# A change to a kernel

A Trainium2 kernel in raw Bass. Each change is traced through the code before it is run; then its result is given, and at the end why.

## The inputs

From the reference program:

~~~python
D_MODEL = 2048
BATCH = 1
SEQ = 512
DEPTH = 1
DEC_BATCH = 8
DEC_SEQ = 4
PAST_LEN = 4096
PAGE_SIZE = 128
D_MIX = D_MODEL
D_A = D_MIX // 2
D_B = D_MIX - D_A
HEAD_A = 64
H_A = D_A // HEAD_A
R_W = D_A // 16
R_A = D_A // 16
R_G = D_A // 8
C_A = 3 * D_A + R_W + R_A + R_G
C_TOT = C_A + 2 * D_B
RWKV_SPLITS = (D_A, 2 * D_A, 3 * D_A, 3 * D_A + R_W, 3 * D_A + R_W + R_A)
N_LRU_BLOCKS = 16
LRU_BW = D_B // N_LRU_BLOCKS
CONV_W = 4
C_LRU = 8.0
P_HEADS = 8
N_KEYS = 128
N_EXPERTS = N_KEYS * N_KEYS
TOPK = 16
D_Q = 256
D_QH = D_Q // 2
PEER_BLOCK = 128
LN_EPS = 1e-5
GN_EPS = 64e-5
ALPHA = (2 * DEPTH) ** 0.25
BETA = (8 * DEPTH) ** -0.25
kernel_name = 'hymba_rwkv7_rglru_peer_decoder_step'
~~~

The reference program's inputs, by name, type and shape:

~~~text
x_prompt: float32 [1, 512, 2048]
x_sample: float32 [8, 4, 2048]
c_prompt: float32 [1, 2048]
c_sample: float32 [8, 2048]
state_shift: float32 [1, 8, 2048]
state_wkv: float32 [1, 8, 16, 64, 64]
state_lru: float32 [1, 8, 1024]
state_conv: float32 [1, 8, 3, 1024]
w_ada: float32 [1, 2048, 12288]
b_ada: float32 [1, 12288]
w_in: float32 [1, 2048, 5376]
mu_shift: float32 [1, 3328]
w0: float32 [1, 1024]
w_w2: float32 [1, 64, 1024]
a0: float32 [1, 1024]
w_a2: float32 [1, 64, 1024]
w_g2: float32 [1, 128, 1024]
k_k: float32 [1, 1024]
k_a: float32 [1, 1024]
r_k: float32 [1, 16, 64]
lnx_w: float32 [1, 1024]
lnx_b: float32 [1, 1024]
conv_w: float32 [1, 4, 1024]
conv_b: float32 [1, 1024]
w_gate_a: float32 [1, 16, 64, 64]
b_gate_a: float32 [1, 1024]
w_gate_i: float32 [1, 16, 64, 64]
b_gate_i: float32 [1, 1024]
lru_lambda: float32 [1, 1024]
w_out: float32 [1, 2048, 2048]
ln1_w: float32 [1, 2048]
ln1_b: float32 [1, 2048]
w_q: float32 [1, 2048, 2048]
sub_keys: float32 [1, 2, 128, 128]
peer_u: float32 [1, 16384, 2048]
peer_v: float32 [1, 16384, 2048]
ln2_w: float32 [1, 2048]
ln2_b: float32 [1, 2048]
~~~

## The kernel

This version passes the check below. Parts that the changes do not touch are left out, as marked.

~~~python
import concourse.bass as bass
from concourse import mybir
from concourse.alu_op_type import AluOpType as ALU
from contextlib import ExitStack
F32 = mybir.dt.float32
F32R = mybir.dt.float32r
U32 = mybir.dt.uint32
I32 = mybir.dt.int32
ACT = mybir.ActivationFunctionType
AX = mybir.AxisListType
P = 128
D = 2048
KT = D // P
SEQ = 512
NB, NS = 8, 4
T = SEQ + NB * NS
# ... lines 17 to 30 left out
NK = 128
HEADS, TOPK = 8, 16
JG = 8
NG = NK // JG
TD = 384
NR4 = NB * NS
# ... lines 37 to 42 left out
ALPHA = 2.0 ** 0.25
# ... lines 44 to 68 left out
def bcast(ap, axis, n):
    v = ap.unsqueeze(axis)
    shape = list(v.shape)
    shape[axis] = n
    return v.broadcast_to(shape)
class Mem:
    used = []
    def __init__(self, nc, stack, tag):
        self.nc, self.stack, self.tag = nc, stack, tag
    def sb(self, name, shape, dt=F32):
        return self.stack.enter_context(self.nc.sbuf_tensor(f"{self.tag}_{name}", shape, dt))
    def sem(self, name):
        s = self.stack.enter_context(self.nc.semaphore(f"{self.tag}_{name}"))
        Mem.used.append(s)
        return s
    def sems(self, name, n):
        return [self.sem(f"{name}{i}") for i in range(n)]
def run(phase, nc, io, g):
    with ExitStack() as stack:
        Mem.used = []
# ... lines 89 to 94 left out
def phase_ada(nc, io, g, stack):
    m = Mem(nc, stack, "ada")
    PS, RING, HT, MOD, PARAM, CS, BADA = (g[x] for x in ("PS", "RING", "HT", "MOD", "PARAM", "CS", "BADA"))
    IDENT, SEL = g["IDENT"], g["SEL"]
    XT = m.sb("XT", [P, KT, T])
# ... lines 100 to 103 left out
    c_in, x_in, b_in, out_sem = m.sem("c_in"), m.sem("x_in"), m.sem("b_in"), m.sem("out")
    w_in = m.sems("w_in", 4)
    (tile_done, sig_ready, cs_ready, bank_free, rows_ready, turned, turned_free, ident_ready, h_ready) = (m.sem(x) for x in (
        "tile_done sig_ready cs_ready bank_free rows_ready turned turned_free ident_ready h_ready").split())
    with nc.Block() as block:
        @block.sync
        def _(sp):
# ... lines 111 to 114 left out
            sp.dma_start(XT[:], io["xT"]).then_inc(x_in, 16)
            sp.dma_start(SHT[:], io["shiftT"]).then_inc(x_in, 16)
            sp.dma_start(PARAM[:], io["par"]).then_inc(x_in, 16)
# ... lines 118 to 125 left out
        def _(act):
# ... lines 127 to 129 left out
            act.sem_inc(bank_free, 2)
            with act.Fori(0, ADA_H // 8) as i:
                for b in range(2):
                    act.wait_ge(tile_done, 8 * i + 4 * b + 4)
                    nc.scalar.activation(MR[:, b, :], PS[:, b, :], ACT.Copy).then_inc(rows_ready, 1)
                    act.drain().then_inc(bank_free, 1)
# ... lines 136 to 148 left out
        def _(pe):
            def group(i, b):
                pe.wait_ge(bank_free, 2 * i + b + 1)
# ... lines 152 to 177 left out
        def _(dve):
# ... lines 179 to 182 left out
            dve.wait_ge(x_in, 48)
            nc.vector.tensor_copy(HT[:, :, SEQ:TP].rearrange("p k (b s) -> p k b s", s=NS + 1)[:, :, :, 0], SHT[:])
            with dve.Fori(0, ADA_H // 8) as i:
                for b in range(2):
                    dve.wait_ge(turned, 2 * i + b + 1)
                    at = bass.ds(8 * i + 4 * b, 4)
                    nc.vector.tensor_tensor(MOD[:, at, :], PS[:, 2 + b, 0:36].rearrange("p (c b) -> p c b", b=9),
                                            bcast(BADA[:, at], 2, 9), ALU.add).then_inc(turned_free, 1)
# ... lines 191 to 197 left out
            xs = XT[:, :, SEQ:T].rearrange("p k (b s) -> p k b s", s=NS)
# ... lines 199 to 203 left out
            nc.vector.tensor_copy(SHO[:, :, 1:9],
                                  HT[:, :, SEQ:TP].rearrange("p k (b s) -> p k b s", s=NS + 1)[:, :, :, NS]).then_inc(h_ready, 1)
def phase_lru(nc, io, g, stack):
    m = Mem(nc, stack, "lru")
    PS, RING, HT, PARAM, LR = g["PS"], g["RING"], g["HT"], g["PARAM"], g["LR"]
    IDENT, BD, MASK, LM, SM, EPSG = (g[x] for x in ("IDENT", "BD", "MASK", "LM", "SM", "EPSG"))
# ... lines 210 to 225 left out
    st_in, out_sem, y_out = m.sem("st_in"), m.sem("out"), g["LRU_OUT"]
    w_in = m.sems("w_in", 4)
    wg_in = m.sems("wg_in", 2)
# ... lines 229 to 231 left out
    (slot_used, wg_used, lr_mm, lr_ev, lr_shift, px_done, pg_done, px_free, pg_free, xp_ready, xc_ready,
     gates_done, gates_free, sig_ready, a_ready, q_ready, s_ready, ge_ready, tile_done, y_ready, iota_ready,
     sp_a, sp_b, sp_c) = (m.sem(x) for x in names)
    y_free, cleared = m.sem("y_free"), m.sem("cleared")
    N0 = 24
    with nc.Block() as block:
        def load_gates(sp, i, slot):
            for blk in range(2):
                rows = slice(64 * blk, 64 * blk + 64)
                sp.dma_start(WG[rows, slot, :, rows], io["w_gate"][i][rows]).then_inc(wg_in[slot], 16)
        @block.sync
        def _(sp):
# ... lines 244 to 249 left out
            sp.wait_ge(cleared, 1)
# ... lines 251 to 314 left out
        def _(act):
            act.wait_ge(cleared, 1)
            for k in range(2):
                act.wait_ge(lr_mm, k + 1)
                nc.scalar.activation(halves(PT[:, k, 1:W1]), PS[:, 2 * k:2 * k + 2, 0:TPH], ACT.Copy).then_inc(lr_ev, 1)
# ... lines 320 to 326 left out
            nc.scalar.activation(SPL[:, 1], SPL[:, 0], ACT.Exp, scale=-1.0).then_inc(sp_b, 1)
            act.wait_ge(sp_a, 2)
            nc.scalar.activation(SPL[:, 3], SPL[:, 2], ACT.Ln).then_inc(sp_b, 1)
            def x_branch(i, par):
# ... lines 331 to 333 left out
                nc.scalar.activation(XP[:, par, 3 + SEQ:].rearrange("p (b s) -> p b s", s=7)[:, :, 3:7],
                                     samples5(PS[:, 1, PB:TPH]), ACT.Copy).then_inc(xp_ready, 1)
# ... lines 336 to 344 left out
            def tile(i, par, last=False):
# ... lines 346 to 352 left out
                nc.scalar.activation(TT[:], RG[:], ACT.Tanh, scale=g["SP8"][:, 0, bass.ds(i, 1)]).then_inc(a_ready, 1)
                nc.scalar.activation(AA[:], RG[:], ACT.Exp, scale=g["SP8"][:, 1, bass.ds(i, 1)]).then_inc(a_ready, 1)
# ... lines 355 to 368 left out
        def _(pool):
# ... lines 370 to 373 left out
            with pool.Fori(0, 8) as i:
                pool.wait_ge(y_ready, i + 1)
                pool.dma_start(io["mix"][8 + i], YB[:]).then_inc(y_out, 16)
                pool.wait_ge(y_out, 16 * i + 16)
                pool.sem_inc(y_free, 1)
        @block.vector
        def _(dve):
# ... lines 381 to 389 left out
            dve.drain().then_inc(cleared, 1)
# ... lines 391 to 449 left out
            def tile(i, par):
# ... lines 451 to 468 left out
                dve.wait_ge(a_ready, 2 * i + 1)
# ... lines 470 to 480 left out
                dve.wait_ge(a_ready, 2 * i + 2)
# ... lines 482 to 502 left out
def phase_rwkv(nc, io, g, stack):
    m = Mem(nc, stack, "rw")
    PS, RING, HT, PARAM, LR = g["PS"], g["RING"], g["HT"], g["PARAM"], g["LR"]
    IDENT, BD, MASK, LM, SM, EPSG = (g[x] for x in ("IDENT", "BD", "MASK", "LM", "SM", "EPSG"))
    MOD, CS, BADA, SEL = g["MOD"], g["CS"], g["BADA"], g["SEL"]
# ... lines 508 to 531 left out
    w_in = m.sems("w_in", 3)
    wlr_in = m.sem("wlr_in")
    si_in, so_out, sp_out, y_out = (g[x] for x in ("SI_IN", "SO_OUT", "SP_OUT", "RW_OUT"))
    MR = m.sb("MR", [P, 3 * P])
    ada_in, ada_used, mr_ready, turned, mod_read = (m.sem(x) for x in "ada_in ada_used mr_ready turned mod_read".split())
    (cleared, slot_used, proj_done, proj_ev, gk_free, banks_idle, act_rows, rows_used, sq_ready, ss_done, ss_ready,
# ... lines 538 to 540 left out
     sd_ready, post_done, mix_free, so_ready, so_free, sp_ready, sp_free) = (m.sem(x) for x in (
# ... lines 542 to 548 left out
    LEVELS = (5, 5, 2)
# ... lines 550 to 561 left out
    with nc.Block() as block:
# ... lines 563 to 614 left out
        def evacuate(act, i):
            A = nc.scalar.activation
            w0, a0 = (PARAM[:, bass.ds(i + PAR[n], 1)] for n in ("w0", "a0"))
            for which in range(6):
# ... lines 619 to 625 left out
                else:
                    A(dst, src, ACT.Copy).then_inc(proj_ev, 1)
            act.drain()
            A(WD[:, 1:W1], WD[:, 1:W1], ACT.Exp, scale=-EXP_HALF).then_inc(rows_in, 1)
# ... lines 630 to 652 left out
        def pe_step(pe, i, step):
# ... lines 654 to 681 left out
            last = LEVELS[step] - 1
# ... lines 683 to 721 left out
            for x in range(2):
                pe.wait_ge(x_ready, 2 * u + (x + 1))
                pe.wait_ge(t_ready, n0 + (2 * last + x + 1))
# ... lines 725 to 807 left out
        def act_step(act, i, step):
# ... lines 809 to 815 left out
            for x in range(2):
                act.wait_ge(x_done, 2 * u + (x + 1))
                A(AXX[:, 2 * x:2 * x + 2, 1, :], PS[:, 4 + x, 0:P].rearrange("p (h c) -> p h c", h=2),
                  ACT.Copy).then_inc(x_ready, 1)
            for lv in range(1, LEVELS[step]):
                for x in range(2):
                    act.wait_ge(z_done, per_level(i, step, 0) + (2 * lv + x + 1))
                    A(ZS[:, 2 * x:2 * x + 2], PS[:, 2 * x, 0:256].rearrange("p (h c) -> p h c", h=2),
                      ACT.Copy).then_inc(z_ready, 1)
            for x in range(2):
                act.wait_ge(aw_done, 2 * u + (x + 1))
                A(AW[:, x].rearrange("p k h c -> p h k c"),
                  PS[:, 4 + x, 0:256].rearrange("p (h k c) -> p h k c", h=2, k=2), ACT.Copy).then_inc(aw_ready, 1)
            act.wait_ge(ada_used, ADA_PAIR * i + (3 * step + MODS[step]))
            A(MR[:, 0:P * MODS[step]], PS[:, 6, 0:P * MODS[step]], ACT.Copy).then_inc(mr_ready, 1)
            if step:
                act.wait_ge(yt_ready, u)
            for x in range(2):
                act.wait_ge(r2_ready, 2 * u + (x + 1))
                A(Y0[:, x], PS[:, 4 + x, 384:512], ACT.Copy).then_inc(y0_ready, 1)
        @block.scalar
        def _(act):
            A = nc.scalar.activation
            act.wait_ge(cleared, 1)
            evacuate(act, 0)
            def pair(i, ahead):
                act.wait_ge(act_rows, i + 1)
                A(SQ[:, 1:W1], KX[:, 1:W1], ACT.Square, scale=PARAM[:, bass.ds(i + PAR["k_k"], 1)]).then_inc(sq_ready, 1)
# ... lines 844 to 853 left out
                A(SQ[:, 0:T], YC[:], ACT.Square).then_inc(ysq_ready, 1)
# ... lines 855 to 861 left out
        def _(pool):
            G = nc.gpsimd
            pool.wait_ge(cleared, 1)
# ... lines 865 to 869 left out
            def pair(i, ahead):
# ... lines 871 to 908 left out
                pool.dma_start(io["mix"][i], YT[:]).then_inc(y_out, 16)
                pool.wait_ge(y_out, 16 * i + 16)
# ... lines 911 to 914 left out
        def prep(dve, i):
# ... lines 916 to 932 left out
            dve.wait_ge(ss_done, i + 1)
# ... lines 934 to 969 left out
        def dve_step(dve, i, step):
# ... lines 971 to 986 left out
            last = LEVELS[step] - 1
# ... lines 988 to 1041 left out
        def dve_modulation(dve, i, step):
# ... lines 1043 to 1045 left out
            nc.vector.tensor_tensor(MOD[:, at, :], PS[:, 6, 3 * P:3 * P + 9 * n].rearrange("p (c b) -> p c b", b=9),
                                    bcast(BADA[:, at], 2, 9), ALU.add).then_inc(mod_read, 1)
# ... lines 1048 to 1080 left out
        def _(dve):
# ... lines 1082 to 1086 left out
            dve.drain().then_inc(cleared, 1)
# ... lines 1088 to 1101 left out
class Norm:
    def __init__(self, nc, m, g, X, wname, bname):
# ... lines 1104 to 1107 left out
        (self.ones_ready, self.mean_done, self.xc_ready, self.sq_ready, self.sq_used, self.sd_ready, self.scaled,
         self.normed) = (m.sem("n_" + x) for x in (
# ... lines 1110 to 1113 left out
    def mean(self, pe, x_ready, kt, first, last):
        pe.wait_ge(x_ready, kt + 1)
        for half in range(2):
            mm = self.nc.tensor.matmul(self.g["PS"][:, 4 + half, 0:TH], self.ONES[:],
                                       self.X[:, bass.ds(kt, 1), TH * half:TH * half + TH].rearrange("p k t -> p (k t)"),
                                       start=first, stop=last)
# ... lines 1120 to 1122 left out
        for kt in range(KT):
            pe.wait_ge(self.sq_ready, kt + 1)
            for half in range(2):
                mm = self.nc.tensor.matmul(self.g["PS"][:, 6 + half, 0:TH], self.ONES[:],
                                           self.SQ[:, kt % 2, TH * half:TH * half + TH],
                                           start=(kt == 0), stop=(kt == KT - 1))
# ... lines 1129 to 1131 left out
        for kt in range(KT):
# ... lines 1133 to 1139 left out
        for kt in range(KT):
# ... lines 1141 to 1143 left out
    def vector(self, dve):
        V, PARAM = self.nc.vector, self.g["PARAM"]
        dve.wait_ge(self.mean_done, 1)
        V.tensor_copy(self.MN[:, 0].rearrange("p (h n) -> p h n", h=2), self.g["PS"][:, 4:6, 0:TH])
        dve.drain()
        for kt in range(KT):
# ... lines 1150 to 1153 left out
        for kt in range(KT):
# ... lines 1155 to 1157 left out
def phase_out(nc, io, g, stack):
    m = Mem(nc, stack, "out")
    PS, MOD, XT, IDENT, XS, XR = g["PS"], g["MOD"], g["XT"], g["IDENT"], g["XS"], g["XR"]
# ... lines 1161 to 1165 left out
    w_in, mix_in = g["W_IN"], m.sems("mix_in", 4)
    (x_in, tile_done, x_ready, bank_free, mh_ready, ml_ready, hi_ready, lo_ready, h2_ready, h2_high, h2_low, xs_done,
     x_out) = (m.sem(x) for x in (
        "x_in tile_done x_ready bank_free mh_ready ml_ready hi_ready lo_ready h2_ready h2_high h2_low xs_done "
        "x_out").split())
    with nc.Block() as block:
        @block.sync
        def _(sp):
# ... lines 1174 to 1182 left out
            sp.dma_start(XT[:], io["xT"]).then_inc(x_in, 16)
            with sp.Fori(0, 7) as i:
                for k in range(2):
                    sp.wait_ge(lo_ready, 2 * i + k + 1)
                    sp.dma_start(WR[:, k, :], io["w_out"][2 * i + (k + 2)]).then_inc(w_in[k], 16)
            for k in range(2):
                sp.wait_ge(lo_ready, KT - 1 + k)
                sp.dma_start(WR[:, k, :], io["w_q"][k]).then_inc(w_in[k], 16)
            for q in range(4):
                sp.wait_ge(norm.normed, 4 * q + 4)
                sp.dma_start(io["x1"][:, 4 * q:4 * q + 4, :], XT[:, 4 * q:4 * q + 4, :]).then_inc(x_out, 16)
            sp.wait_ge(x_out, 64)
        @block.tensor
        def _(pe):
            def tile(i, k, first=False):
                pe.wait_ge(bank_free, 4 * i + k + 1)
                pe.wait_ge(lo_ready, 4 * i + k + 1)
# ... lines 1200 to 1227 left out
        def _(act):
            A = nc.scalar.activation
            def high(k):
                A(r32(WH[:, k % 2]), WR[:, k % 2], ACT.Copy).then_inc(hi_ready, 1)
            act.wait_ge(w_in[0], 16)
            high(0)
            for q in range(4):
                act.wait_ge(mix_in[q], 16)
                A(r32(MH[:, 4 * q:4 * q + 4]), MIX[:, q % 2], ACT.Copy).then_inc(mh_ready, 1)
# ... lines 1237 to 1244 left out
            for kt in range(KT):
                act.wait_ge(h2_ready, kt + 1)
                A(r32(MH[:, kt]), TMP[:, kt % 4], ACT.Copy).then_inc(h2_high, 1)
# ... lines 1248 to 1257 left out
        def _(dve):
            V = nc.vector
            dve.sem_inc(bank_free, 2)
            norm.start(dve)
            def low(i, k):
                dve.wait_ge(hi_ready, 4 * i + k + 1)
                V.tensor_tensor(r32(WL[:, k % 2]), WR[:, k % 2], WH[:, k % 2], ALU.subtract).then_inc(lo_ready, 1)
# ... lines 1265 to 1270 left out
            dve.wait_ge(x_in, 16)
            def group(i, last):
                for k in range(4):
                    ct = 4 * i + k
                    tmp = TMP[:, k % 2]
                    ps = PS[:, 2 * (k % 2):2 * (k % 2) + 2, :]
                    gate = MOD[:, bass.ds(ct + 2 * KT, 1), :].rearrange("p c b -> p (c b)")
# ... lines 1278 to 1282 left out
                    dve.drain().then_inc(bank_free, 1)
                    x = XT[:, bass.ds(ct, 1), :].rearrange("p c t -> p (c t)")
                    V.scalar_tensor_tensor(x, x, ALPHA, tmp, ALU.mult, ALU.add).then_inc(x_ready, 1)
                    if not (last and k >= 2):
# ... lines 1287 to 1292 left out
            for kt in range(KT):
# ... lines 1294 to 1297 left out
                scale, shift = MOD[:, 4 * KT + kt], MOD[:, 3 * KT + kt]
                dve.wait_ge(norm.normed, kt + 1)
                V.tensor_scalar(tmp[:, 0:SEQ], XT[:, kt, 0:SEQ], scale[:, 0:1], shift[:, 0:1], ALU.mult, ALU.add)
                V.tensor_tensor(samples4(tmp[:, SEQ:T]), samples4(XT[:, kt, SEQ:T]), bcast(scale[:, 1:9], 2, NS), ALU.mult)
                dve.drain()
                V.tensor_tensor(samples4(tmp[:, SEQ:T]), samples4(tmp[:, SEQ:T]), bcast(shift[:, 1:9], 2, NS), ALU.add)
                dve.drain().then_inc(h2_ready, 1)
GATE_BATCH = 4
GATES = TD // GATE_BATCH
# ... lines 1307 to 1309 left out
def dots_of(n):
    each = NK - UA
    return range(PICKS * (n - UA) // each, PICKS * (n - UA + 1) // each)
def phase_up(nc, io, g, stack):
    m = Mem(nc, stack, "up")
    PS, IDENT, XS, XR, CF, EI = (g[x] for x in ("PS", "IDENT", "XS", "XR", "CF", "EI"))
    WR, WH, WL, HH, HL = (g[x] for x in ("WR", "WH", "WL", "HH", "HL"))
    ZB = m.sb("ZB", [P, 2, TD])
    RT = m.sb("RT", [P, 3, TD])
    EG = m.sb("EG", [P, NT, 3, P])
    ZS = m.sb("ZS", [P, PICKS])
    IOTA = m.sb("IOTA", [P, NK])
    with ExitStack() as early:
        r = Mem(nc, early, "rt")
        KEYS = r.sb("KEYS", [P, 2, NK])
        QT = r.sb("QT", [P, 2, NT * P])
        SC = r.sb("SC", [P, 4, 2, NT, NK])
# ... lines 1327 to 1338 left out
    OH = m.sb("OH", [P, 2, 2, GATE_BATCH, NK])
    STG = m.sb("STG", [P, 2, NG, 16, JG])
    UR = m.sb("UR", [P, DOT_RING, D])
    w_in, w_base = g["W_IN"], 8 * KT
    (keys_in, used, bank_free, q_ready, sc_done, sc_free, sc_ready, iota_ready, ex_in, ex_ready, eg_ready, rt_ready,
     rt_read, hi_ready, lo_pool, lo_dve, oh_ready, tab_done, tab_free, ur_free,
     dots_done, zs_ready) = (m.sem(x) for x in (
        "keys_in used bank_free q_ready sc_done sc_free sc_ready iota_ready ex_in ex_ready eg_ready rt_ready "
        "rt_read hi_ready lo_pool lo_dve oh_ready tab_done tab_free ur_free "
        "dots_done zs_ready").split())
    z_out, stored, u_in = m.sems("z_out", 2), m.sems("stored", 2), g["U_GOT"]
    NP = NQ + UA
    with nc.Block() as block:
        @block.sync
        def _(sp):
# ... lines 1354 to 1359 left out
            for i in range(2, NQ + NK):
                free(i - 2)
                sp.dma_start(WR[:, i % 2, :], io["w_q"][i] if i < NQ else io["peer_u"][i - NQ]).then_inc(w_in[i % 2], 16)
            for i in range(2):
                free(NQ + NK - 2 + i)
                sp.dma_start(WR[:, i % 2, :], io["peer_v"][i]).then_inc(w_in[i % 2], 16)
        @block.tensor
        def _(pe):
            def query(i):
                pe.wait_ge(bank_free, i + 1)
# ... lines 1370 to 1375 left out
                mm.then_inc(used, 1)
# ... lines 1377 to 1383 left out
            def u_tile(par, lo_sem, lo_value, free_value):
                pe.wait_ge(bank_free, free_value)
                pe.wait_ge(lo_sem, lo_value)
                for kt in range(KT):
                    at = slice(P * kt, P * kt + P)
                    mm = product(nc, PS[:, 2 * par, 0:TD], WH[:, par, at], WL[:, par, at],
                                 HH[:, kt, 0:TD], HL[:, kt, 0:TD], kt == 0, kt == KT - 1)
                mm.then_inc(used, 1)
            def tables(slot, oh, value, free_value):
                pe.wait_ge(tab_free, free_value)
                pe.wait_ge(oh_ready, value)
                for q in range(GATE_BATCH):
                    mm = nc.tensor.matmul(PS[:, 4 + slot, NK * q:NK * q + NK], OH[:, oh, 0, q, :], OH[:, oh, 1, q, :],
# ... lines 1397 to 1409 left out
            for t in range(TD // P):
                for j in range(3):
                    mm = nc.tensor.transpose(PS[:, 4 + t, P * j:P * j + P], EG[:, t, j, :], IDENT[:])
# ... lines 1413 to 1417 left out
            with pe.Fori(0, (NK - UA - GATES) // 8) as it:
# ... lines 1419 to 1421 left out
        def _(act):
            A = nc.scalar.activation
            gd = io["gd"].rearrange("g p t j -> p g t j")
            act.sem_inc(bank_free, 2)
            act.sem_inc(sc_ready, 1)
            def high(i):
                act.wait_ge(w_in[i % 2], w_base + 16 * (i // 2) + 16)
                A(r32(WH[:, i % 2]), WR[:, i % 2], ACT.Copy).then_inc(hi_ready, 1)
            def scores(i):
# ... lines 1431 to 1434 left out
                A(SC[:, head % 4, half, 0:4, :].rearrange("p t k -> p (t k)"), PS[:, 4 + 2 * half, :], ACT.Copy)
                A(SC[:, head % 4, half, 4, :], PS[:, 5 + 2 * half, 0:P], ACT.Copy)
                act.drain().then_inc(sc_ready, 1)
            def gates(b):
# ... lines 1439 to 1442 left out
                A(STG[:, half].rearrange("p g t j -> p t g j")[:, GATE_BATCH * (b % 4):GATE_BATCH * (b % 4) + GATE_BATCH],
                  PS[:, 4 + b % 4, :].rearrange("p (t g j) -> p t g j", t=GATE_BATCH, g=NG), ACT.Copy).then_inc(tab_free, 1)
                if b % 4 == 3:
                    act.wait_ge(tab_free, 4 + b + 1)
                    act.dma_start(gd[:, :, 16 * (b // 4):16 * (b // 4) + 16, :].rearrange("p g t j -> p g (t j)"),
# ... lines 1448 to 1450 left out
            for i in range(NQ):
                act.wait_ge(used, i + 1)
                A(QT[:, i % 2, 0:TH], PS[:, 2 * (i % 2), 0:TH], ACT.Copy)
                A(QT[:, i % 2, TH:SEQ], PS[:, 2 * (i % 2) + 1, 0:SEQ - TH], ACT.Copy)
                A(QT[:, i % 2, SEQ:SEQ + P].rearrange("p (r t) -> p r t", r=REP),
                  bcast(PS[:, 2 * (i % 2) + 1, SEQ - TH:TH], 1, REP), ACT.Copy).then_inc(q_ready, 1)
                act.drain().then_inc(bank_free, 1)
# ... lines 1458 to 1461 left out
            for n in range(NK):
                act.wait_ge(used, NQ + n + 1)
                if n >= 2:
                    act.wait_ge(z_out[n % 2], 16 * (n // 2))
                A(ZB[:, n % 2], PS[:, 2 * (n % 2), 0:TD], ACT.Gelu_apprx_tanh).then_inc(bank_free, 1)
                if n < NK - 2:
                    high(NQ + n + 2)
                act.wait_ge(bank_free, 2 + NQ + n + 1)
# ... lines 1470 to 1473 left out
                if n == UA - 1:
                    for t in range(TD // P):
                        act.wait_ge(rt_ready, t + 1)
                        A(RT[:, :, P * t:P * t + P], PS[:, 4 + t, 0:3 * P].rearrange("p (j t) -> p j t", j=3),
                          ACT.Copy).then_inc(rt_read, 1)
# ... lines 1479 to 1483 left out
            for half in range(2):
                act.wait_ge(stored[half], 16 * (GATES // 8))
                act.wait_ge(z_out[half], 16 * (NK // 2))
        @block.gpsimd
        def _(pool):
            nc.gpsimd.iota(IO16[:], [[1, TOPK]], base=0, channel_multiplier=0,
                           allow_small_or_imprecise_dtypes=True)
            nc.gpsimd.iota(IOTA[:], [[1, NK]], base=0, channel_multiplier=0,
                           allow_small_or_imprecise_dtypes=True).then_inc(iota_ready, 1)
            for i in range(NP):
                pool.wait_ge(hi_ready, i + 1)
# ... lines 1495 to 1504 left out
        def _(dve):
# ... lines 1506 to 1519 left out
            for h in range(HEADS):
# ... lines 1521 to 1525 left out
                V.tensor_tensor(CA[:], bcast(VV[:, 0], 3, TOPK), bcast(VV[:, 1], 2, TOPK), ALU.add)
# ... lines 1527 to 1537 left out
                for j in range(2):
                    V.tensor_tensor(EQ[:, j], bcast(HF[:, j], 3, TOPK), bcast(bcast(IO16[:], 1, TOPK), 1, NT),
                                    ALU.is_equal)
                dve.drain()
                for j in range(2):
                    V.tensor_tensor(EQ[:, j], EQ[:, j], bcast(IF[:, j], 2, TOPK), ALU.mult)
# ... lines 1544 to 1547 left out
            V.scalar_tensor_tensor(EI[:, 0:P], EG[:, 3, 0, :], float(NK), EG[:, 3, 1, :], ALU.mult, ALU.add)
            for r in range(REP):
                rows = slice(NR4 * r, NR4 * r + NR4)
                V.scalar_tensor_tensor(EI[rows, P:PICKS], EG[rows, 4, 0, r:P:REP], float(NK), EG[rows, 4, 1, r:P:REP],
# ... lines 1552 to 1554 left out
            dve.drain()
            V.tensor_tensor(SV[:], SV[:], bcast(SM1[:], 3, TOPK), ALU.subtract)
            dve.drain().then_inc(ex_in, 1)
            dve.wait_ge(ex_ready, 1)
            V.tensor_reduce(SM1[:], SV[:], AX.X, ALU.add)
            dve.drain()
            V.reciprocal(SM1[:], SM1[:])
            dve.drain()
            V.tensor_tensor(EG[:, :, 2, :].rearrange("p t (h k) -> p t h k", h=HEADS), SV[:], bcast(SM1[:], 3, TOPK),
                            ALU.mult)
            dve.drain().then_inc(eg_ready, 1)
            def low(i):
                dve.wait_ge(hi_ready, i + 1)
                V.tensor_tensor(r32(WL[:, i % 2]), WR[:, i % 2], WH[:, i % 2], ALU.subtract).then_inc(lo_dve, 1)
            def one_hot(b):
                if b >= 2:
                    dve.wait_ge(tab_done, b - 1)
                for q in range(GATE_BATCH):
                    t = GATE_BATCH * b + q
                    V.tensor_scalar(OH[:, b % 2, 0, q, :], IOTA[:], RT[:, 0, t:t + 1], RT[:, 2, t:t + 1],
                                    ALU.is_equal, ALU.mult)
                V.tensor_tensor(OH[:, b % 2, 1], bcast(IOTA[:], 1, GATE_BATCH),
                                bcast(RT[:, 1, GATE_BATCH * b:GATE_BATCH * b + GATE_BATCH], 2, NK), ALU.is_equal)
                dve.drain().then_inc(oh_ready, 1)
            def dot(j):
                dve.wait_ge(u_in[j % DOT_RING], 16 * (j // DOT_RING) + 16)
                row = UR[:, j % DOT_RING, :]
                V.scalar_tensor_tensor(row, row, 1.0, (XS if j < P else XR)[:], ALU.mult, ALU.mult,
                                       accum_out=ZS[:, j:j + 1])
                dve.drain().then_inc(ur_free, 1)
            for n in range(UA, NK):
                low(NQ + n)
                if n == UA:
                    dve.wait_ge(rt_read, TD // P)
                for b in batches_of(n):
                    one_hot(b)
                for j in dots_of(n):
                    dot(j)
            dve.drain().then_inc(dots_done, 1)
            dve.wait_ge(zs_ready, 1)
            V.tensor_tensor(CF[:, 0:P], ZS[:, 0:P], EG[:, 3, 2, :], ALU.mult)
            for r in range(REP):
# ... lines 1597 to 1642 stand in the diff
                pe.wait_ge(lo_ready, 16 * gi + (8 * par + c + 1))
                for ct in range(2):
                    pe.wait_ge(bank_free, 32 * gi + (16 * par + 2 * c + ct + 1))
                    for j in range(JG):
                        if c == 0 and ct == 0:
                            pe.wait_ge(bl_ready, 16 * gi + (8 * par + j + 1))
                        at = slice(2 * P * j + P * ct, 2 * P * j + P * ct + P)
                        mm = product(nc, PS[:, (2 * c + ct) % 8, 0:TD], WH[:, c % 2, at], WL[:, c % 2, at],
                                     BH[:, par, j, :], BL[:, par, j, :], j == 0, j == JG - 1)
                    mm.then_inc(ya_ready if ct == 0 else used, 1)
            with pe.Fori(0, NG // 2) as gi:
                for par in range(2):
                    for c in range(8):
                        v_tile(gi, par, c)
        @block.scalar
        def _(act):
            A = nc.scalar.activation
            act.sem_inc(bank_free, 8)
            def high(v):
                act.wait_ge(w_in[v % 2], w_base + 16 * (v // 2) + 16)
                A(r32(WH[:, v % 2]), WR[:, v % 2], ACT.Copy).then_inc(hi_ready, 1)
            def split(a):
                act.wait_ge(a_ready, a + 1)
                A(r32(BH[:, (a // JG) % 2, a % JG, :]), AF[:, a % 2], ACT.Copy).then_inc(bh_ready, 1)
            high(0)
# ... lines 1668 to 1681 stand in the diff
                if j >= ROW_RING:
                    pool.wait_ge(vr_free, j - ROW_RING + 1)
                pool.indirect_dma_start(VR[:, j % ROW_RING, :], None, io["v_rows"],
                                        bass.IndirectOffsetOnAxis(EI[:, j:j + 1], 0)).then_inc(v_in[j % ROW_RING], 16)
            for k in range(ROW_RING):
                pool.wait_ge(v_in[k], 16 * len(range(k, PICKS, ROW_RING)))
        @block.vector
        def _(dve):
            V = nc.vector
            def low(v):
                dve.wait_ge(hi_ready, v + 1)
# ... lines 1693 to 1703 stand in the diff
                dve.wait_ge(bh_ready, a + 1)
                V.tensor_tensor(r32(BL[:, (a // JG) % 2, a % JG, :]), AF[:, a % 2], BH[:, (a // JG) % 2, a % JG, :],
                                ALU.subtract).then_inc(bl_ready, 1)
            def collect(v):
                c = v % 8
                for ct in range(2):
                    if ct == 0:
# ... lines 1711 to 1742 stand in the diff
    MOD, XT, YA, YS, YR, PS, IDENT = (g[x] for x in ("MOD", "XT", "YA", "YS", "YR", "PS", "IDENT"))
# ... lines 1744 to 1777 stand in the diff
            V = nc.vector
            for r in range(REP):
                rows = slice(NR4 * r, NR4 * r + NR4)
# ... lines 1781 to 1797 stand in the diff
        def _(sp):
            for q in range(4):
                sp.dma_start(XT[:, 4 * q:4 * q + 4, :], io["x1"][:, 4 * q:4 * q + 4, :]).then_inc(x_in[q], 16)
            for q in range(4):
                sp.wait_ge(norm.normed, 4 * q + 4)
                sp.dma_start(io["y"][:, 4 * q:4 * q + 4, :], XT[:, 4 * q:4 * q + 4, :]).then_inc(y_out, 16)
            sp.wait_ge(y_out, 64)
def phase_rest(nc, io, g):
    with ExitStack() as tail:
        m = Mem(nc, tail, "tail")
        g.update({
            "WR": m.sb("WR", [P, 2, D]), "WH": m.sb("WH", [P, 2, D]), "WL": m.sb("WL", [P, 2, D]),
            "CF": m.sb("CF", [P, PICKS]), "EI": m.sb("EI", [P, PICKS], U32),
        })
        g["W_IN"] = m.sems("w_in", 2)
        with ExitStack() as first:
            f = Mem(nc, first, "first")
            g.update({"HH": f.sb("HH", [P, KT, T]), "HL": f.sb("HL", [P, KT, T]), "XS": f.sb("XS", [P, D]),
                      "XR": f.sb("XR", [P, D])})
            with ExitStack() as out:
                g["XT"] = Mem(nc, out, "first").sb("XT", [P, KT, T])
# ... lines 1819 to 1825 stand in the diff
def program(nc, io):
    with ExitStack() as top:
        m = Mem(nc, top, "all")
        g = {
            "PS": top.enter_context(nc.psum_tensor("PS", [P, 8, 512], F32)),
            "MOD": m.sb("MOD", [P, ADA, 9]),
            "PARAM": m.sb("PARAM", [P, NPAR]),
            "IDENT": m.sb("IDENT", [P, P]),
            "EPSG": m.sb("EPSG", [P, 2]),
            "U_GOT": m.sems("u_got", DOT_RING), "V_GOT": m.sems("v_got", ROW_RING),
            "LRU_OUT": m.sem("lru_out"), "RW_OUT": m.sem("rw_out"), "SI_IN": m.sem("si_in"),
            "SO_OUT": m.sem("so_out"), "SP_OUT": m.sem("sp_out"),
        }
        with ExitStack() as mixer:
            mx = Mem(nc, mixer, "mix")
            g.update({
                "RING": mx.sb("RING", [P, 4, D]), "HT": mx.sb("HT", [P, KT, TP]),
                "CS": mx.sb("CS", [P, KT, CB]), "SEL": mx.sb("SEL", [P, 9]), "BADA": mx.sb("BADA", [P, ADA]),
                "LR": mx.sb("LR", [P, 2, W1]), "BD": mx.sb("BD", [P, P]), "MASK": mx.sb("MASK", [P, 4, P]),
                "LM": mx.sb("LM", [P, 5, P]), "SM": mx.sb("SM", [P, W1]), "SP8": mx.sb("SP8", [P, 2, 8]),
            })
            run(phase_ada, nc, io, g)
            run(phase_lru, nc, io, g)
            run(phase_rwkv, nc, io, g)
        phase_rest(nc, io, g)
INPUTS = {
    "xT": (P, KT, T), "cT": (P, KT, 9), "shiftT": (P, KT, NB), "w_ada": (ADA, P, D), "b_ada": (P, ADA),
    "par": (P, NPAR), "w_in": (42, P, D), "w_gate": (8, P, 2, 64), "lru0": (P, 8, 8), "conv0": (P, 8, 24),
    "w_lr": (8, P, 2, P), "wkv0": (8, P, NB, 64), "w_out": (KT, P, D), "w_q": (KT, P, D), "keys": (P, 2, NK),
    "peer_u": (NK, P, D), "peer_v": (NK, P, D), "u_rows": (NK * NK, D), "v_rows": (NK * NK, D),
}
OUTPUTS = {
    "y": (P, KT, T), "shift_out": (P, KT, 9), "wkv_p": (8, P, 64), "wkv_s": (8, P, NB, 64), "lru_out": (P, 8, 9),
    "conv_out": (P, 8, 27),
}
SCRATCH = {"mix": (KT, P, T), "x1": (P, KT, T), "gd": (NG, P, TD, JG), "z": (NK, P, TD)}
def laid_out(i):
    import numpy as np
    def cols(v):
        return v.reshape(-1, P).T
    def tiles(w):
        k, c = w.shape
        return w.reshape(k // P, P, c // P, P).transpose(2, 1, 0, 3).reshape(c // P, P, -1)
    def chan(x):
        return x.T.reshape(-1, P, x.shape[0]).transpose(1, 0, 2)
    x = np.concatenate([i["x_prompt"][0], i["x_sample"].reshape(NB * NS, D)])
# ... lines 1872 to 1875 left out
    out = {
# ... lines 1877 to 1886 left out
        "peer_u": i["peer_u"][0].reshape(P, NK, KT, P).transpose(1, 3, 2, 0).reshape(NK, P, D),
        "peer_v": i["peer_v"][0].reshape(P, NG, JG, 8, 2 * P).transpose(1, 3, 0, 2, 4).reshape(NK, P, D),
# ... lines 1889 to 1891 left out
def gathered(o):
# ... lines 1893 to 1898 left out
    return (y[None, :SEQ], y[SEQ:].reshape(NB, NS, D), sh[None, :1], wp[None, None], lru[None, :1], conv[None, :1],
            sh[None, 1:], ws[None], lru[None, 1:], conv[None, 1:])
def kernel(**inputs):
# ... lines 1902 to 1906 left out
    io = {k: nc.dram_tensor(f"in_{k}", s, F32, kind="ExternalInput").ap() for k, s in INPUTS.items()}
    io.update({k: nc.dram_tensor(f"out_{k}", s, F32, kind="ExternalOutput").ap() for k, s in OUTPUTS.items()})
    io.update({k: nc.dram_tensor(f"tmp_{k}", s, F32).ap() for k, s in SCRATCH.items()})
# ... lines 1910 to 1912 left out
~~~

## The check

Each version is built for the chip and then run in the instruction-level simulator with its race detector on. The run must end, and the outputs must be finite and agree with the reference within bounds. A version can fail by a data race, a semaphore race, a deadlock, NaN or inf, wrong values, a read of memory that it has not written, or a refusal by the build. The simulator fills memory that was never written with NaN and refuses most reads of bytes that still belong to an earlier tile.

## Change 1, to the kernel above

~~~diff
--- before.py
+++ after.py
@@ -1597,46 +1597,48 @@
                 rows = slice(NR4 * r, NR4 * r + NR4)
                 V.tensor_tensor(CF[rows, P:PICKS], ZS[rows, P:PICKS], EG[rows, 4, 2, r:P:REP], ALU.mult)
 ROW_RING = 3
+Z_RING = 4
 def phase_down(nc, io, g, stack):
     m = Mem(nc, stack, "dn")
     PS, YA, YS, YR, CF, EI, WR, WH, WL = (g[x] for x in ("PS", "YA", "YS", "YR", "CF", "EI", "WR", "WH", "WL"))
-    GG = m.sb("GG", [P, TD, JG])
-    ZI = m.sb("ZI", [P, 2, TD])
+    GG = m.sb("GG", [P, 2, TD, JG])
+    ZI = m.sb("ZI", [P, Z_RING, TD])
     AF = m.sb("AF", [P, 2, TD])
     BH = m.sb("BH", [P, 2, JG, TD])
     BL = m.sb("BL", [P, 2, JG, TD])
     VR = m.sb("VR", [P, ROW_RING, D])
     w_in, w_base = g["W_IN"], 8 * KT + 8 * (NQ + NK)
-    z_in, v_in = m.sems("z_in", 2), g["V_GOT"]
-    (g_in, gg_free, hi_ready, lo_ready, used, a_ready, bh_ready, bl_ready, ya_ready, bank_free, vr_free,
+    z_in, g_in, v_in = m.sems("z_in", Z_RING), m.sems("g_in", 2), g["V_GOT"]
+    (gg_free, hi_ready, lo_ready, used, a_ready, bh_ready, bl_ready, ya_ready, bank_free, vr_free,
      cleared) = (m.sem(x) for x in (
-        "g_in gg_free hi_ready lo_ready used a_ready bh_ready bl_ready ya_ready bank_free vr_free cleared").split())
+        "gg_free hi_ready lo_ready used a_ready bh_ready bl_ready ya_ready bank_free vr_free cleared").split())
     NV = 8 * NG
     with nc.Block() as block:
         @block.sync
         def _(sp):
             def load_z(a):
-                if a >= 2:
-                    sp.wait_ge(a_ready, a - 1)
-                sp.dma_start(ZI[:, a % 2], io["z"][a]).then_inc(z_in[a % 2], 16)
+                if a >= Z_RING:
+                    sp.wait_ge(a_ready, a - Z_RING + 1)
+                sp.dma_start(ZI[:, a % Z_RING], io["z"][a]).then_inc(z_in[a % Z_RING], 16)
             def load_gates(gi):
-                if gi:
-                    sp.wait_ge(gg_free, gi)
-                sp.dma_start(GG[:], io["gd"][gi]).then_inc(g_in, 16)
+                if gi >= 2:
+                    sp.wait_ge(gg_free, gi - 1)
+                sp.dma_start(GG[:, gi % 2], io["gd"][gi]).then_inc(g_in[gi % 2], 16)
             load_gates(0)
-            for a in range(JG):
+            for a in range(Z_RING):
                 load_z(a)
             load_gates(1)
-            load_z(JG)
+            for a in range(Z_RING, JG + Z_RING):
+                load_z(a)
+            load_gates(2)
             for v in range(NV):
                 if v + 2 < NV:
                     sp.wait_ge(lo_ready, v + 1)
                     sp.dma_start(WR[:, v % 2, :], io["peer_v"][v + 2]).then_inc(w_in[v % 2], 16)
-                a = JG + v + 1
-                if a < NK:
-                    if a % JG == 0:
-                        load_gates(a // JG)
-                    load_z(a)
+                if JG + Z_RING + v < NK:
+                    load_z(JG + Z_RING + v)
+                if v % JG == JG - 1 and v // JG + 3 < NG:
+                    load_gates(v // JG + 3)
         @block.tensor
         def _(pe):
             def v_tile(gi, par, c):
@@ -1668,14 +1670,13 @@
             for a in range(JG):
                 split(a)
             high(1)
+            split(JG)
             for v in range(NV):
-                if JG + v < NK:
-                    if v % JG == 0 and v:
-                        act.wait_ge(used, v)
-                    split(JG + v)
                 if v + 2 < NV:
                     act.wait_ge(used, v + 1)
                     high(v + 2)
+                if JG + v + 1 < NK:
+                    split(JG + v + 1)
         @block.gpsimd
         def _(pool):
             for j in range(PICKS):
@@ -1693,11 +1694,11 @@
                 V.tensor_tensor(r32(WL[:, v % 2]), WR[:, v % 2], WH[:, v % 2], ALU.subtract).then_inc(lo_ready, 1)
             def gated(a):
                 if a % JG == 0:
-                    dve.wait_ge(g_in, 16 * (a // JG) + 16)
-                dve.wait_ge(z_in[a % 2], 16 * (a // 2) + 16)
+                    dve.wait_ge(g_in[a // JG % 2], 16 * (a // JG // 2) + 16)
+                dve.wait_ge(z_in[a % Z_RING], 16 * (a // Z_RING) + 16)
                 if a >= 2:
                     dve.wait_ge(bl_ready, a - 1)
-                V.tensor_tensor(AF[:, a % 2], ZI[:, a % 2], GG[:, :, a % JG], ALU.mult).then_inc(a_ready, 1)
+                V.tensor_tensor(AF[:, a % 2], ZI[:, a % Z_RING], GG[:, a // JG % 2, :, a % JG], ALU.mult).then_inc(a_ready, 1)
                 if a % JG == JG - 1:
                     dve.drain().then_inc(gg_free, 1)
             def rest(a):
@@ -1711,32 +1712,32 @@
                         dve.wait_ge(ya_ready, v + 1)
                     else:
                         dve.wait_ge(used, v + 1)
-                    y = YA[:, 2 * c + ct, 0:TD]
+                    y = YA[:, 2 * c + ct, :]
                     V.tensor_tensor(y, y, PS[:, (2 * c + ct) % 8, 0:TD], ALU.add).then_inc(bank_free, 1)
             def row(j):
                 dve.wait_ge(v_in[j % ROW_RING], 16 * (j // ROW_RING) + 16)
                 y = (YS if j < P else YR)[:]
                 V.scalar_tensor_tensor(y, VR[:, j % ROW_RING, :], CF[:, j:j + 1], y, ALU.mult, ALU.add)
                 dve.drain().then_inc(vr_free, 1)
-            V.memset(YA[:, :, 0:TD], 0.0)
+            V.memset(YA[:], 0.0)
             V.memset(YS[:], 0.0)
             V.memset(YR[:], 0.0)
             low(0)
-            for a in range(JG):
+            for a in range(JG + 1):
                 gated(a)
                 if a:
                     rest(a - 1)
             for v in range(NV):
-                if JG + v - 1 < NK:
-                    rest(JG + v - 1)
                 if v + 1 < NV:
                     low(v + 1)
+                if JG + v < NK:
+                    rest(JG + v)
                 if v:
                     collect(v - 1)
                 for j in range(PICKS * v // NV, PICKS * (v + 1) // NV):
                     row(j)
-                if JG + v < NK:
-                    gated(JG + v)
+                if JG + v + 1 < NK:
+                    gated(JG + v + 1)
             collect(NV - 1)
 def phase_final(nc, io, g, stack):
     m = Mem(nc, stack, "fin")
@@ -1744,34 +1745,34 @@
     SUM4 = m.sb("SUM4", [P, NR4])
     sum4_ready = m.sem("sum4_ready")
     norm = Norm(nc, m, g, XT, "ln2_w", "ln2_b")
-    x_ready, y_out, ys_done, ys_read = (m.sem(x) for x in ("x_ready", "y_out", "ys_done", "ys_read"))
+    SS = m.sb("SS", [P, KT, NR4])
+    x_ready, y_out, ys_done, ss_done, ss_read, x_scaled = (m.sem(x) for x in (
+        "x_ready y_out ys_done ss_done ss_read x_scaled").split())
     x_in = m.sems("x_in", 4)
     with nc.Block() as block:
         @block.tensor
         def _(pe):
-            for kt in range(KT):
-                mm = nc.tensor.transpose(PS[:, kt // 4, P * (kt % 4):P * (kt % 4) + P], YS[:, P * kt:P * kt + P], IDENT[:])
-                if kt % 4 == 3:
-                    mm.then_inc(ys_done, 1)
             pe.wait_ge(sum4_ready, 1)
             for kt in range(KT):
                 mm = nc.tensor.matmul(PS[:, 4, NR4 * kt:NR4 * kt + NR4], YR[:, P * kt:P * kt + P], SUM4[:],
                                       start=True, stop=True)
-            mm.then_inc(ys_done, 1)
+            mm.then_inc(ss_done, 1)
+            for kt in range(KT):
+                nc.tensor.transpose(PS[:, kt // 4, P * (kt % 4):P * (kt % 4) + P], YS[:, P * kt:P * kt + P],
+                                    IDENT[:]).then_inc(ys_done, 1)
             pe.wait_ge(norm.ones_ready, 1)
-            pe.wait_ge(ys_read, 5)
+            pe.wait_ge(ss_read, 1)
             for kt in range(KT):
                 norm.mean(pe, x_ready, kt, first=(kt == 0), last=(kt == KT - 1))
             norm.variance(pe)
         @block.scalar
         def _(act):
+            act.wait_ge(ss_done, 1)
+            nc.scalar.activation(SS[:], PS[:, 4, :].rearrange("p (k t) -> p k t", k=KT), ACT.Copy).then_inc(ss_read, 1)
             for q in range(4):
-                act.wait_ge(ys_done, q + 1)
-                nc.scalar.activation(YA[:, 4 * q:4 * q + 4, TD:SEQ], PS[:, q, :].rearrange("p (k t) -> p k t", k=4),
-                                     ACT.Copy).then_inc(ys_read, 1)
-            act.wait_ge(ys_done, 5)
-            nc.scalar.activation(YA[:, :, SEQ:T], PS[:, 4, :].rearrange("p (k t) -> p k t", k=KT),
-                                 ACT.Copy).then_inc(ys_read, 1)
+                act.wait_ge(x_in[q], 16)
+                nc.scalar.activation(XT[:, 4 * q:4 * q + 4, :], XT[:, 4 * q:4 * q + 4, :], ACT.Copy,
+                                     scale=ALPHA).then_inc(x_scaled, 1)
             norm.scalar(act)
         @block.vector
         def _(dve):
@@ -1781,17 +1782,20 @@
                 V.tensor_copy(SUM4[rows, :], IDENT[rows, rows])
             dve.drain().then_inc(sum4_ready, 1)
             norm.start(dve)
-            dve.wait_ge(ys_read, 5)
+            dve.wait_ge(ss_read, 1)
+            ss = SS[:].rearrange("p k (b s) -> p k b s", s=NS)
+            V.tensor_tensor(ss, ss, bcast(MOD[:, 5 * KT:6 * KT, 1:9], 3, NS), ALU.mult)
+            dve.drain()
             for kt in range(KT):
-                V.tensor_scalar(YA[:, kt, 0:SEQ], YA[:, kt, 0:SEQ], MOD[:, 5 * KT + kt, 0:1], None, ALU.mult)
-            ys = YA[:, :, SEQ:T].rearrange("p k (b s) -> p k b s", s=NS)
-            V.tensor_tensor(ys, ys, bcast(MOD[:, 5 * KT:6 * KT, 1:9], 3, NS), ALU.mult)
-            dve.drain()
-            for kt in range(KT):
+                gate = MOD[:, 5 * KT + kt, 0:1]
                 if kt % 4 == 0:
-                    dve.wait_ge(x_in[kt // 4], 16)
-                V.scalar_tensor_tensor(XT[:, kt, :], XT[:, kt, :], ALPHA, YA[:, kt, :], ALU.mult, ALU.add)\
-                    .then_inc(x_ready, 1)
+                    dve.wait_ge(x_scaled, kt // 4 + 1)
+                    xs = XT[:, kt:kt + 4, SEQ:T]
+                    V.tensor_tensor(xs, xs, SS[:, kt:kt + 4], ALU.add)
+                V.scalar_tensor_tensor(XT[:, kt, 0:TD], YA[:, kt, :], gate, XT[:, kt, 0:TD], ALU.mult, ALU.add)
+                dve.wait_ge(ys_done, kt + 1)
+                V.scalar_tensor_tensor(XT[:, kt, TD:SEQ], PS[:, kt // 4, P * (kt % 4):P * (kt % 4) + P], gate,
+                                       XT[:, kt, TD:SEQ], ALU.mult, ALU.add).then_inc(x_ready, 1)
             dve.drain()
             norm.vector(dve)
         @block.sync
@@ -1819,7 +1823,7 @@
                 run(phase_out, nc, io, g)
             run(phase_up, nc, io, g)
         last = Mem(nc, tail, "last")
-        g.update({"YA": last.sb("YA", [P, KT, T]), "YS": last.sb("YS", [P, D]), "YR": last.sb("YR", [P, D])})
+        g.update({"YA": last.sb("YA", [P, KT, TD]), "YS": last.sb("YS", [P, D]), "YR": last.sb("YR", [P, D])})
         run(phase_down, nc, io, g)
         g["XT"] = last.sb("XT", [P, KT, T])
         run(phase_final, nc, io, g)
~~~

### Trace

1. The hunks, in order.
   - `phase_down` buffers: `GG` gains a slot axis, `ZI` goes from 2 to 4 slots, and `g_in` becomes two semaphores.
   - Sync queue: `load_z` and `load_gates` get new distances and waits.
   - ACT queue: `split(JG)` moves ahead of the loop, and `split(JG + v + 1)` follows `high(v + 2)`.
   - DVE queue: `gated` gets new indices and runs one tile further ahead, `rest` is shifted, and `YA` is now TD wide.
   - `phase_final`, PE: the sample matmuls into bank 4 come first, then 16 transposes into banks 0-3, each incrementing `ys_done`.
   - `phase_final`, ACT: copies bank 4 to the new `SS` and scales `XT` by ALPHA.
   - `phase_final`, DVE: accumulates into `XT` directly, reading banks 0-3.
   - `phase_rest`: `YA` is `[P, KT, TD]`.

2. Space in `phase_down`. `GG` adds 12288 bytes, `ZI` adds 3072, and `YA` gives back 16*160*4 = 10240, a net of +5120.
   - The slices `EI[rows, P:PICKS]` against `r:P:REP` give PICKS = 160.
   - WR, WH, WL: 49152. CF, EI: 1280. YA, YS, YR: 40960.
   - GG 24576, ZI 6144, AF 3072, BH 24576, BL 24576, VR 24576: 107520.
   - MOD (96 columns of 9): 3456. IDENT and EPSG: 520.
   - Total 202888 plus PARAM, against about 212,800 usable. PARAM may take about 9,900 bytes, or about 2,480 columns. `NPAR` is left out, but a table of per-channel columns for D = 2048 needs far fewer. `phase_final` frees about 105 KiB and adds 2 KiB for `SS`.

3. `ZI` slots. `load_z(a)` for a >= 4 waits for `a_ready` >= a-3, so `gated(a-4)` has finished with that slot. Load 4 needs 1, load 11 needs 8, and load 127 (v = 115) needs 124. `gated(8)` waits for `z_in[0]` >= 48, which loads 0, 4 and 8 supply. `gated(a-4)` had itself waited for its load, so two DMAs never share a slot semaphore in flight. This closes.

4. `GG` slots. Gates 0 and 1 load freely; gates 2 wait for `gg_free` >= 1, the drain after `gated(7)`. At v = 7 gates 3 wait for 2, after `gated(15)`. The last is v = 103: 12+3 = 15, waiting for 14. `gated(16)` waits for `g_in[0]` >= 32, the sum of gates 0 and 2. The DMA shape `[P, TD, JG]` matches `GG[:, gi % 2]`.

5. Can ACT overwrite `BH` while PE reads it? `split(16)` at v = 7 reuses group 0 and follows `act.wait_ge(used, v + 1)`, here 8, so tiles 0-7 are complete. `split(24)` at v = 15 follows `used` >= 16. The last split is 127 at v = 118, where `v + 2 < NV` still holds. `BL` follows because `rest(a)` waits for `bh_ready` >= a+1. The deleted `wait_ge(used, v)` is thus covered.

6. `AF`: `gated(a)` waits for `bl_ready` >= a-1, so `rest(a-2)`, and before it `split(a-2)`, are done. In the prologue `gated(8)` needs 7, and `rest(6)` ran in the previous trip.

7. Deadlock at trip v of DVE.
   - `low(v + 1)` needs `high(v + 1)`, which needs `used` >= v, so tile v-1.
   - That tile needs `bl_ready` of at most v+7; `rest` has reached index v+7, a count of v+8.
   - Its bank needs `bank_free` of 2v; 8 + 2(v-1) are there.
   - `rest(JG + v)` needs `split(JG + v)` in ACT trip v-1; its `gated` ran in DVE trip v-1.
   - Weight v+1 is issued in SP trip v-1. The earlier SP trip v-2 needs `a_ready` >= v+7, already given.
   - At v = 0, `gated(8)` and `split(8)` are in the prologues. At v = 119, `rest(127)` is the last. No cycle appears.

8. `collect` adds `PS[..., 0:TD]` into `YA[:, 2 * c + ct, :]`, both 384 wide, and every `YA` byte gets `V.memset(YA[:], 0.0)`. Each trip contains a `row` whose drain parts successive uses.

9. `phase_final`, values. Tokens 0-383 come from `YA`, 384-511 from transposed `YS`, and 512-543 from `SS`. ACT scales `XT` after `x_in[q]`, and DVE waits for `x_scaled` >= kt//4+1. The result is ALPHA*x + gate*y for all columns. Column ranges of the three DVE writes are disjoint, and `x_ready` is on the last of them. `SS` is multiplied by the gate and drained before use. Operands are legal: one PSUM tensor input, the other in SBUF, with a `[P, 1]` pointer scalar.

10. Bank 4: the 16 matmuls fill disjoint 32-column pieces, none accumulating. ACT reads after `ss_done`, and `norm.mean` writes banks 4-5 after `pe.wait_ge(ss_read, 1)`. This closes.

11. Banks 0-3: is each read apart from PE writes to the same bank? PE issues transposes kt = 0, 1, 2, 3 into bank 0 at columns 0, 128, 256, 384, each with `.then_inc(ys_done, 1)`, and no wait stands between them. DVE runs `dve.wait_ge(ys_done, kt + 1)`. At kt = 0 it needs only 1, then reads bank 0 columns 0:128. Transposes 1, 2 and 3 into bank 0 are ordered with that read by nothing. The removed code incremented only at `kt % 4 == 3`, giving one increment per completed bank.

12. Do other waits supply the order? `ss_read` depends on the matmuls before the transposes. `x_scaled` depends on the `XT` DMA and ACT, not on PE. `norm.ones_ready` orders nothing in that direction. At kt = 4 a count of 5 completes bank 0 but leaves transposes 5-7 of bank 1 open; kt = 8 and 12 repeat it. Only kt = 3, 7, 11 and 15 wait for a full bank.

13. Disjoint columns do not save it. The Trainium skill's PSUM page says a TensorE write and a VectorE read in the same bank and quadrant collide even on different columns, and asks for semaphore guards by bank. Both accesses cover all 128 partitions. In time the `XT` load and the ACT scaling may delay DVE until PE has finished, so bytes could be right and a check of actual overlap might stay quiet; a check of ordering would not.

14. Weighing. `phase_down` closes on slots, semaphores and progress. The fault met first is the unordered pair of the `ys_done` >= 1 read of bank 0 and transpose kt = 1 into bank 0. The missing order is present on every schedule, though physical overlap is only possible. The forecast is a PSUM bank conflict reported as a data race, with a pass remaining possible if only coinciding accesses count.

Verdict before the run: it fails with a data race (chance of passing: 40 in 100).

### Result

The version failed with a data race.

~~~text
PsumBankConflict: PSUM bank conflict (core 0): DVE READ(PS) and the earlier PE WRITE(PS) both use PSUM bank 0, partitions 0-31, and nothing orders them: the earlier instruction is PE instruction #21805 and engine DVE is only synchronized with PE instructions through #21802.
Prior Instruction I-19630 :  PE Matmult out=[dt.float32@PS_set+384:[[4096, 128], [1, 128]]] in=[dt.float32@all_IDENT_set:[[128, 128], [1, 128]], dt.float32@last_YS_set+384:[[2048, 128], [1, 128]]] start_tensor_calc=True stop_tensor_calc=True is_transpose=True tile_size=(128, 128) tile_position=(0, 0)  update:S[fin_ys_done]++1
Current Instruction I-19849 : DVE TensorScalarPtr wait:S[fin_ys_done]>=1 out=[dt.float32@last_XT_set+384:[[8704, 128], [1, 128]]] in=[dt.float32@PS_set:[[4096, 128], [1, 128]], dt.float32@all_MOD_set+720:[[864, 128], [1, 1]], dt.float32@last_XT_set+384:[[8704, 128], [1, 128]]] op0=AluOpType.mult reverse0=False op1=AluOpType.add reverse1=False apply_transpose=False is_tensor_scalar_addr=False is_scalar_tensor_tensor=True is_tensor_tensor_scan=False negate_second_output=False  update:S[fin_x_ready]++1
~~~

## Trying a fix

Step 11 found it. Instruction I-19849 is the DVE read at kt = 0, waiting for ys_done >= 1; I-19630, at byte 384 of YS, is a transpose into bank 0. PE #21802 is the first transpose and #21805 the fourth. The wait must cover all four.

~~~diff
--- before.py
+++ after.py
@@ -1794,5 +1794,5 @@
                     V.tensor_tensor(xs, xs, SS[:, kt:kt + 4], ALU.add)
                 V.scalar_tensor_tensor(XT[:, kt, 0:TD], YA[:, kt, :], gate, XT[:, kt, 0:TD], ALU.mult, ALU.add)
-                dve.wait_ge(ys_done, kt + 1)
+                dve.wait_ge(ys_done, 4 * (kt // 4) + 4)
                 V.scalar_tensor_tensor(XT[:, kt, TD:SEQ], PS[:, kt // 4, P * (kt % 4):P * (kt % 4) + P], gate,
                                        XT[:, kt, TD:SEQ], ALU.mult, ALU.add).then_inc(x_ready, 1)
~~~

Four transposes fill each bank and each adds one to ys_done, so the waits become 4, 8, 12 and 16, and every read follows the last write to its bank. Later PE writes go to banks 4 to 7. All 16 increments precede the first wait of PE on x_ready, so no cycle arises. The remaining risk is a second fault in phase_final, such as one in left-out lines of Norm, that the first one hid. Chance of passing: 88 in 100.

The patched version passed the check.

The patched version passed, so the run confirms that the new waits order the accesses and that no second fault shows up; it was not run on a chip. The patch cures the fault and gives up only the overlap of a read with later transposes into its own bank. In the first paragraph of this section, "at byte 384 of YS" should say element 384: `YS[:, P * kt:P * kt + P]` starts there at kt = 3. No other printed line needs mending.

## Why change 1 failed

The rule comes from the message and from the Trainium skill's PSUM page: a VectorE read and a TensorE write that share a bank and quadrant must be ordered, even in different columns. Before the change, `if kt % 4 == 3:` gave one increment per finished bank, and ACT read whole banks after `act.wait_ge(ys_done, q + 1)`.

By the skill, accesses that coincide on a chip raise `PSUM_COLLISION` and can return wrong data. Whether these coincide is not run: DVE also waits for the `XT` load and the ACT scaling, so PE has likely finished first.

The trace in hindsight. The forecast was right. Step 11 decided it, with step 12 excluding the other waits and step 13 giving the bank rule.

One naming in step 14 misses the report: "the `ys_done` >= 1 read of bank 0 and transpose kt = 1". That pair is unordered too, but the message prints the transpose of kt = 3. Step 14's doubt, "if only coinciding accesses count", is settled: the message objects to missing order. Step 12 says that `x_scaled` depends "not on PE". It does depend on PE, because `act.wait_ge(ss_done, 1)` stands before the scaling on the ACT queue. That wait covers only the matmuls before the transposes, so the conclusion of step 12 holds. Step 2 rested on a guess at `NPAR`; the build produced a program, and the patched version keeps the same buffers, so space is settled. The pass of the patched version also supports steps 3 to 10 as far as the simulator goes.

To carry over. When a semaphore increment moves from once per PSUM bank to once per piece of a bank, check that each read on another engine is still ordered, before or after, with every TensorE write to the same bank and quadrant, not only with the write of its own columns.
